# A change to a kernel

A Trainium2 kernel in raw Bass for eight cores. Each change is traced through the code before it is run; then its result is given, and at the end why.

## The inputs

From the reference program:

~~~python
D_MODEL = 1024
BATCH = 16
SEQ = 2048
DEPTH = 1
D_FF = 2816
N_HEADS = 8
QK_NOPE_DIM = 64
QK_ROPE_DIM = 32
QK_HEAD_DIM = QK_NOPE_DIM + QK_ROPE_DIM
V_HEAD_DIM = 64
Q_LORA_RANK = 384
KV_LORA_RANK = 256
CONV_DIM = 1024
CONV_WIDTH = 3
ROPE_THETA = 10000.0
Q_BLOCK = 128
NORM_EPS = 1e-6
ATTN_OUT_DIM = N_HEADS * V_HEAD_DIM
N_BRANCHES = 2
IN_SIZES = (Q_LORA_RANK, KV_LORA_RANK, QK_ROPE_DIM, CONV_DIM, CONV_DIM, CONV_DIM, D_MODEL, D_MODEL)
IN_DIM = sum(IN_SIZES)
IN_SPLITS = tuple(int(s) for s in np.cumsum(IN_SIZES)[:-1])
kernel_name = "hybrid_mla_shortconv_macaron_block"
def setup_inputs(seed: int = 0) -> dict:
    key = jax.random.key(seed)
    ks = jax.random.split(key, 32)
    def w(k, shape, fan_in):
        return jax.random.normal(k, shape, jnp.float32) * fan_in ** -0.5
    def gain(k, n):
        return 1.0 + 0.02 * jax.random.normal(k, (n,), jnp.float32)
    positions = jnp.broadcast_to(jnp.arange(SEQ, dtype=jnp.int32)[None, :], (BATCH, SEQ))
    return {
        "x": jax.random.normal(ks[0], (BATCH, SEQ, D_MODEL), jnp.float32),
        "positions": positions,
        "ffn1_norm": gain(ks[1], D_MODEL),
        "ffn1_w_gate": w(ks[2], (D_MODEL, D_FF), D_MODEL),
        "ffn1_w_up": w(ks[3], (D_MODEL, D_FF), D_MODEL),
        "ffn1_w_down": w(ks[4], (D_FF, D_MODEL), D_FF),
        "mix_norm": gain(ks[5], D_MODEL),
        "w_in": w(ks[6], (D_MODEL, IN_DIM), D_MODEL),
        "gate_bias": 0.01 * jax.random.normal(ks[7], (N_BRANCHES * D_MODEL,), jnp.float32),
        "q_a_norm": gain(ks[8], Q_LORA_RANK),
        "w_uq": w(ks[9], (Q_LORA_RANK, N_HEADS * QK_HEAD_DIM), Q_LORA_RANK),
        "kv_a_norm": gain(ks[10], KV_LORA_RANK),
        "w_uk": w(ks[11], (KV_LORA_RANK, N_HEADS * QK_NOPE_DIM), KV_LORA_RANK),
        "w_uv": w(ks[12], (KV_LORA_RANK, N_HEADS * V_HEAD_DIM), KV_LORA_RANK),
        "q_head_norm": gain(ks[13], QK_HEAD_DIM),
        "k_head_norm": gain(ks[14], QK_HEAD_DIM),
        "w_proj_attn": w(ks[15], (ATTN_OUT_DIM, D_MODEL), ATTN_OUT_DIM),
        "conv_w": w(ks[16], (CONV_WIDTH, CONV_DIM), CONV_WIDTH),
        "w_proj_conv": w(ks[17], (CONV_DIM, D_MODEL), CONV_DIM),
        "w_out": w(ks[18], (D_MODEL, D_MODEL), D_MODEL),
        "ffn2_norm": gain(ks[19], D_MODEL),
        "ffn2_w_gate": w(ks[20], (D_MODEL, D_FF), D_MODEL),
        "ffn2_w_up": w(ks[21], (D_MODEL, D_FF), D_MODEL),
        "ffn2_w_down": w(ks[22], (D_FF, D_MODEL), D_FF),
    }
~~~

## The kernel

This version passes the check below. Parts that the changes do not touch are left out, as marked.

~~~python
import math
import numpy as np
import concourse.bass as bass
import concourse.mybir as mybir
from concourse.bass_utils import run_bass_kernel_spmd
F32 = mybir.dt.float32
BF16 = mybir.dt.bfloat16
I32 = mybir.dt.int32
AF = mybir.ActivationFunctionType
ALU = mybir.AluOpType
AX = mybir.AxisListType
NCORES = 8
S = 2048
D = 1024
DFF = 2816
NH = 8
# ... lines 17 to 19 left out
TOK = 4096
G = 512
TPG = G // 128
NG = TOK // G
GPS = S // G
NTILE = TOK // 128
NFC = DFF // 128
NSB = TOK // 1024
# ... lines 28 to 32 left out
P_GKH = 152
P_TRI = 248
P_ID = 376
P_G0 = 504
NPAR = 512
# ... lines 38 to 46 stand in the diff
        self.w = None
# ... lines 48 to 55 stand in the diff
        self.ops = []
# ... lines 57 to 63 stand in the diff
            self.deps.append(d)
        return d
    def close(self):
        for d in self.deps:
# ... lines 68 to 78 left out
    def _flat(lst):
        out = []
        for d in lst:
            if isinstance(d, (list, tuple)):
                out.extend(Sched._flat(d))
            else:
                out.append(d)
        return out
    def op(self, eng, fns, cost, reads=(), writes=(), key=None, sem=None, byt=0, after=(), lat=0.0):
        o = Op()
        o.eng = eng
        o.fns = fns if isinstance(fns, list) else [fns]
# ... lines 91 to 98 stand in the diff
            if d.one:
                for q in d.r:
                    if q.eng != eng:
                        deps[q.n] = q
        for d in writes:
            for x in [d] + (d.al or []):
                if x.w is not None:
                    deps[x.w.n] = x.w
                for q in x.r:
                    deps[q.n] = q
        for q in after:
            deps[q.n] = q
        if sem is not None:
            q = self.last_on.get(sem)
            if q is not None:
                deps[q.n] = q
            self.last_on[sem] = o
        o.deps = list(deps.values())
        o.succ = []
        for q in o.deps:
            q.succ.append(o)
        for d in writes:
            d.w, d.r = o, []
        for d in reads:
            if not any(d is w_ for w_ in writes):
# ... lines 124 to 131 stand in the diff
        at = [0.0] * len(self.ops)
        seq = {e: [] for e in engs}
        ev = []
        for o in self.ops:
            if not o.deps:
# ... lines 137 to 142 stand in the diff
            t, kind, n = _pop(import_heap)
            if kind == 0:
                o = self.ops[n]
                _push(ready[o.eng], (o.key, n))
# ... lines 147 to 157 stand in the diff
                dma_free = max(dma_free, t + o.cost + 1.3) + o.byt / 300e3
                fin = dma_free + 0.7 + o.lat
            else:
# ... lines 161 to 166 stand in the diff
                gap = 0.12
                if q.eng == "pe":
                    gap = 0.0 if e == "pe" and o.sem is None else 0.3
                elif e == "pe":
# ... lines 171 to 178 left out
    def emit(self, end_sems):
        nc = self.nc
        hs = {e: nc.alloc_semaphore("e_" + e) for e in ("pe", "act", "dve", "pool")}
        for s_ in self.last_on:
            hs[s_] = nc.alloc_semaphore("d_" + s_)
# ... lines 184 to 191 left out
        every.sort(key=lambda o: o.st)
# ... lines 193 to 195 left out
        left = len(self.ops)
        while left:
            moved = False
            for e, lst in self.seq.items():
                while ptr[e] < len(lst) and all(q.n in done for q in lst[ptr[e]].deps):
# ... lines 201 to 205 left out
                    for q in sorted(o.deps, key=lambda q: -q.fin):
                        if q.eng == e == "pe" and q.sem is None:
                            continue
                        sn = q.sem or q.eng
# ... lines 210 to 217 left out
                    sn = o.sem or e
                    inc = 16 * len(o.fns) if o.sem else 1
# ... lines 220 to 225 left out
        for s_ in end_sems:
            prog["sp"].append((0, hs[s_], cnt[s_]))
        def run(e, lst):
            for it in lst:
                if it[0] == 0:
                    e.wait_ge(it[1], it[2])
                    continue
                o, h = it[1], it[2]
                if o.sem:
                    for f in o.fns:
                        f(e).then_inc(h, 16)
                else:
                    for f in o.fns[:-1]:
                        f(e)
                    o.fns[-1](e).then_inc(h, 1)
# ... lines 241 to 256 left out
def _push(h, x):
    h.append(x)
    i = len(h) - 1
    while i > 0:
        p = (i - 1) >> 1
        if h[p] <= x:
            break
        h[i] = h[p]
        i = p
    h[i] = x
def _pop(h):
    top = h[0]
    x = h.pop()
    n = len(h)
    if n:
        i = 0
        while True:
            c = 2 * i + 1
            if c >= n:
                break
            if c + 1 < n and h[c + 1] < h[c]:
                c += 1
            if x <= h[c]:
                break
            h[i] = h[c]
            i = c
        h[i] = x
    return top
# ... lines 285 to 297 left out
    for hf in range(2):
# ... lines 299 to 310 left out
def pack_weights(inp):
    f32 = np.float32
    def kt(w):
        w = np.asarray(w, f32)
        K, N = w.shape
# ... lines 316 to 330 left out
        lo, hi = c * 128, (c + 1) * 128
# ... lines 332 to 335 left out
    for hf in range(2):
# ... lines 337 to 346 left out
    par = np.zeros((128, NPAR), f32)
# ... lines 348 to 364 left out
def c_mm(*cols):
    return sum(max(n, 60) / 2400.0 + 0.0025 for n in cols)
def c_act(n, ptr=0):
    return 0.19 + 0.093 * ptr + n * 0.000833
def c_dve(n, rate=1.0):
    return (n / rate + 140) / 960.0
# ... lines 371 to 374 left out
def build_program():
    nc = bass.Bass("TRN2", target_bir_lowering=False)
    OFF, WTOT = plan_offsets()
    W2LO = OFF["lat"][0]
    W2TOT = WTOT - W2LO
    x_d = nc.dram_tensor("x", [TOK, D], F32, kind="ExternalInput").ap()
    pos_d = nc.dram_tensor("pos", [128, NTILE], I32, kind="ExternalInput").ap()
    par_d = nc.dram_tensor("par", [128, NPAR], F32, kind="ExternalInput").ap()
    gn_d = nc.dram_tensor("gn", [128, 3712], F32, kind="ExternalInput").ap()
    ws_d = nc.dram_tensor("ws", [128, WTOT], F32, kind="ExternalInput").ap()
    out_d = nc.dram_tensor("out", [TOK, D], F32, kind="ExternalOutput").ap()
    x1_d = nc.dram_tensor("x1", [TOK, D], F32, kind="Internal").ap()
    x2_d = nc.dram_tensor("x2", [TOK, D], F32, kind="Internal").ap()
# ... lines 388 to 390 left out
    w2_d = nc.dram_tensor("w2", [128, W2TOT], BF16, kind="Internal").ap()
    sc = Sched(nc)
# ... lines 393 to 408 left out
        buf = object()
# ... lines 410 to 413 left out
    par, mk = sb("par_sb", [128, P_TRI], F32)
# ... lines 415 to 425 left out
    latg, mk = sb("latg", [128, 640], F32)
# ... lines 427 to 430 left out
    d_negM = mk()
    mh, mk = sb("mh", [128, 16], F32)
    d_mh = mk()
    hb, mk = sb("hb", [128, 16], F32)
# ... lines 435 to 486 left out
    xn, d_xn = [], []
# ... lines 488 to 504 left out
    wl, mk = sb("wl", [128, 8, 672], BF16)
# ... lines 506 to 508 left out
    latn, mk = sb("latn", [128, 640], BF16)
    d_latn = mk()
    ssl, mk = sb("ssl", [128, 2, 4], F32)
    d_ssl = [mk(f"{i}", 16 * i, 16 * i + 16) for i in range(2)]
    rl, mk = sb("rl", [128, 2, 4], F32)
# ... lines 514 to 520 left out
    krb, mk = sb("krb", [128, 2, 32], F32)
# ... lines 522 to 529 left out
    hM, d_hM = [], []
# ... lines 531 to 536 left out
    qg, mk = sb("qg", [128, 768], F32)
    d_qg = mk()
    SQ, mk = sb("SQ", [128, 768], F32)
    d_SQ = mk()
# ... lines 541 to 544 left out
    ltT, d_ltT = [], []
# ... lines 546 to 551 left out
    kf, mk = sb("kf", [128, NH, 128], BF16)
    d_kf = mk()
    QT, d_QT = [], []
# ... lines 555 to 560 left out
    KT, d_KT, Vc, d_V = [], [], [], []
# ... lines 562 to 571 left out
    pt, d_pt = [], []
# ... lines 573 to 576 left out
    rec, mk = sb("rec", [128, G], F32)
    d_rec = [mk("0"), mk("1")]
    atT, d_at = [], []
# ... lines 580 to 586 left out
    ub, d_ub, zb, d_zb = [], [], [], []
# ... lines 588 to 601 left out
    cvT, mk = sb("cvT", [128, 8, G], BF16)
# ... lines 603 to 605 left out
    d_mg = [mk(f"{c}", c * 1024, c * 1024 + 1024) for c in range(8)]
    tg, d_tg = [], []
# ... lines 608 to 611 left out
    xm, d_xm = [], []
# ... lines 613 to 620 left out
    d_par0 = mk()
    idb, mk = sb("idb", [128, 128], BF16)
    d_id = mk()
# ... lines 624 to 629 left out
    tI, mk = sb("tI", [128, NTILE, 16], I32)
    d_tI = mk()
    pos_t, mk = sb("pos_sb", [128, NTILE], I32)
    d_pos = mk()
# ... lines 634 to 643 stand in the diff
    d_hm = [sc.dep(f"hm_{t}") for t in range(NTILE)]
    d_h2 = [sc.dep(f"h2_{t}") for t in range(NTILE)]
    d_w1 = [sc.dep(f"w1_{c}") for c in range(NFC)]
    sc.close()
    cnt = {"bk": 0, "gu": 0, "st": 0, "xin": 0, "xr": 0, "rng": 0, "sg": 0, "tg": 0, "pt": 0, "S": 0, "O": 0, "D": 0, "xm": 0}
    def nxt(k, n):
        v = cnt[k] % n
        cnt[k] += 1
        return v
    def dma(eng, sem, fn, byt, reads=(), writes=(), after=(), key=None, tr=False):
        cost = 0.6 if eng == "pool" else 1.4 if tr else 0.5
        return op(eng, fn, cost, reads, writes, key=key, sem=sem, byt=byt, after=after, lat=1.0 if tr else 0.0)
    def wload(eng, sem, name, dst, wr, lo=0, hi=None, key=None, after=()):
        o, f = OFF[name]
        hi = f if hi is None else hi
        return dma(eng, sem, lambda e: e.dma_start(out=dst, in_=ws_d[:, o + lo:o + hi]), 128 * (hi - lo) * 4,
                   writes=wr, key=key, after=after)
    d_w2 = {}
    def w2load(sem, name, dst, wr, lo=0, hi=None, key=None):
        o, f = OFF[name]
        hi = f if hi is None else hi
        a, b = o + lo - W2LO, o + hi - W2LO
        rd = [d for (x, y), d in d_w2.items() if x < b and a < y]
        return dma("pool", sem, lambda e: e.dma_start(out=dst, in_=w2_d[:, a:b]), 128 * (hi - lo) * 2,
                   reads=rd, writes=wr, key=key)
    def rsqrt(dst, d_dst, src, d_src, n, mul, key=None):
# ... lines 670 to 673 left out
    def norm(src, d_src, gain, d_gain, dst, d_dst, key=None):
# ... lines 675 to 686 left out
    sc.key = 250.0
# ... lines 688 to 724 left out
    def late(marks):
        dma("sp", "set4", lambda e: e.dma_start(out=latg[:], in_=gn_d[:, 3072:3712]), 327680, writes=[d_latg], after=[marks[0]])
        dma("sp", "set5", lambda e: e.dma_start(out=gain1[:], in_=gn_d[:, 1024:2048]), 524288, writes=[d_gain1], after=[marks[0]])
        dma("sp", "set6", lambda e: e.dma_start(out=gain2[:], in_=gn_d[:, 2048:3072]), 524288, writes=[d_gain2], after=[marks[0]])
    def ffn(f, base):
        F = FF[f]
# ... lines 731 to 736 stand in the diff
            tt = t
            src, d_src = (xin[t], [d_xin[t]]) if t < 3 else (xr[0], d_xr[0])
            i = t % NXI
            xls.append(dma("sp", f"x0_{t}", lambda e: e.dma_start(out=src[:], in_=x_d[t * 128:(t + 1) * 128, :]), 524288, writes=[d_src]))
            n = nxt("st", NST)
            ss_, rr_ = st_ss[:, n:n + 1], st_rr[:, n:n + 1]
            op("act", lambda e: e.activation(out=xn[i][:], in_=src[:], func=AF.Square, accum_out=ss_),
               c_act(1024) + 0.15, [d_src], [d_xn[i], d_ss[n]])
# ... lines 745 to 757 stand in the diff
                g = 2 * s + j
                sl = g % 3
                if f == 0:
                    for tt in range(TPG):
# ... lines 762 to 768 left out
                        xls.append(dma("sp", f"x0_{t}" if t < 6 else f"xin{i}", lambda e, t=t, src=src: e.dma_start(
                            out=src[:], in_=x_d[t * 128:(t + 1) * 128, :]), 524288, writes=[d_src],
                            after=[xls[t - 2]] if t in (4, 5) else []))
                        norm(src, d_src, gain0, d_gain0, xn[i], d_xn[i])
                        dma("sp", f"xn{i}", lambda e, sl=sl, tt=tt, i=i: e.dma_start_transpose(
                            out=hT[sl][:, :, tt * 128:(tt + 1) * 128], in_=xn[i][:]), 400000, tr=True,
                            reads=[d_xn[i]], writes=[d_hT[sl][tt]])
                else:
                    key(k0 - 50 + j * 4)
                    dma("sp", f"h2T{sl}", lambda e, g=g, sl=sl: e.dma_start_transpose(
                        out=hT[sl][:], in_=h2_d[g * G:(g + 1) * G, :]), 1600000, tr=True,
                        reads=d_h2[g * TPG:(g + 1) * TPG], writes=d_hT[sl])
            for c in range(NFC):
# ... lines 782 to 786 left out
                elif f == 0:
                    dma("pool", f"gu{i}", lambda e, c=c, flat=flat: e.dma_start(out=flat, in_=w1_d[c]), 524288,
                        reads=[d_w1[c]], writes=[d_gu[i]])
# ... lines 790 to 792 left out
                if s == 0 and (c in (4, 7, 10, 13, 16, 19)):
# ... lines 794 to 798 left out
                    if f == 0:
                        wload("pool", f"wd{kk}", "0wd", dst, d_wd[ka:kb_], ka * 1024, kb_ * 1024, after=[marks[c - 4]])
                    else:
                        w2load(f"wd{kk}", "1wd", dst, d_wd[ka:kb_], ka * 1024, kb_ * 1024)
# ... lines 803 to 819 stand in the diff
                    dma("act", f"w1s{c % 4}", lambda e, c=c, flat=flat: e.dma_start(out=w1_d[c], in_=flat), 524288,
# ... lines 821 to 827 stand in the diff
                key(k0 + 300 + tt * 10)
                i = nxt("xr", 3)
                src, rd = (x_d, []) if f == 0 else (x2_d, [d_x2[t]])
                aft = [marks[s * NFC + min(NFC - 1, 14 + tt)]]
# ... lines 832 to 845 stand in the diff
                    q = t % 2
                    norm(xr[i], d_xr[i], gain1, d_gain1, ho[q], d_ho[q])
                    dma("sp", f"hms{q}", lambda e, t=t, q=q: e.dma_start(out=hm_d[t * 128:(t + 1) * 128, :], in_=ho[q][:]),
                        262144, reads=[d_ho[q]], writes=[d_hm[t]])
                else:
                    dma("sp", f"out{i}", lambda e, t=t, i=i: e.dma_start(out=out_d[t * 128:(t + 1) * 128, :], in_=xr[i][:]),
# ... lines 852 to 865 stand in the diff
    w2load("wl", "lat", wl[:].rearrange("p k n -> p (k n)"), [d_wl])
    w2load("wu", "uqkv", wu[:], [d_wu])
    sc.key = LB + 220
    wqv = wu[:, 0:2304].rearrange("p (k n) -> p k n", k=3)
    wkv = wu[:, 2304:4352].rearrange("p (k n) -> p k n", k=2)
# ... lines 871 to 874 left out
    def qkv(g):
        gi, sl = g % GPS, g % 2
        kb = MB + g * 100 - 160 if g else LB + 250
        sc.key = kb - 10
        dma("sp", f"hM{sl}", lambda e: e.dma_start_transpose(out=hM[sl][:], in_=hm_d[g * G:(g + 1) * G, :]), 1600000, tr=True,
            reads=d_hm[g * TPG:(g + 1) * TPG], writes=[d_hM[sl]])
        for tt in range(TPG):
            p = tt % 2
            t = g * TPG + tt
# ... lines 884 to 912 stand in the diff
            cs, sn = cosT[:, t, :], sinT[:, t, :]
            kv_ = krb[:, p, :].rearrange("p (a f) -> p a f", a=2)
            ka_, kc_ = kra[:].rearrange("p (a f) -> p a f", a=2), krc[:].rearrange("p (a f) -> p a f", a=2)
            op("pool", lambda e, kv_=kv_, ka_=ka_, cs=cs: e.tensor_tensor(out=ka_, in0=kv_, in1=cs[:, None, :].broadcast_to([128, 2, 16]),
                                                                         op=ALU.mult), c_pool(32), [d_krb[p], d_cos], [d_kra])
            op("pool", lambda e, kv_=kv_, kc_=kc_, sn=sn: e.tensor_tensor(out=kc_, in0=kv_, in1=sn[:, None, :].broadcast_to([128, 2, 16]),
                                                                         op=ALU.mult), c_pool(32), [d_krb[p], d_sin], [d_krc])
            op("pool", lambda e, p=p: e.tensor_tensor(out=kbr[:, p, 0:16], in0=kra[:, 0:16], in1=krc[:, 16:32], op=ALU.subtract),
               c_pool(16), [d_kra, d_krc], [d_kbr[p]])
# ... lines 922 to 945 stand in the diff
            op("pool", lambda e, p=p: e.tensor_scalar(out=ssh[:, p, 8:16], in0=ssh[:, p, 8:16], scalar1=ssl[:, p, 2:3], scalar2=None,
                                                      op0=ALU.add), 0.6, [d_sshk[p], d_ssl[p]], [d_sshk[p]])
            rsqrt(rh[:, p, 8:16], d_rhk[p], ssh[:, p, 8:16], d_sshk[p], 8, 1.0 / DQK)
            qv = qg[:].rearrange("p (h d) -> p h d", h=8)
# ... lines 950 to 954 left out
            op("dve", lambda e, q4=q4, b4=b4, sn=sn: e.tensor_tensor(out=b4, in0=q4, in1=sn[:, None, None, :].broadcast_to([128, 8, 2, 16]),
                                                                    op=ALU.mult), c_dve(256), [d_qg, d_sin], [d_rpb])
            op("dve", lambda e, q4=q4, a4=a4, b4=b4: e.tensor_tensor(out=q4[:, :, 0, :], in0=a4[:, :, 0, :], in1=b4[:, :, 1, :],
                                                                    op=ALU.subtract), c_dve(128), [d_rpa, d_rpb], [d_qg])
            op("dve", lambda e, q4=q4, a4=a4, b4=b4: e.tensor_tensor(out=q4[:, :, 1, :], in0=a4[:, :, 1, :], in1=b4[:, :, 0, :],
# ... lines 960 to 966 stand in the diff
                                                      in1=rh[:, p, 8:16, None].broadcast_to([128, 8, 32]), op=ALU.mult),
               c_pool(256), [d_kbr[p], d_rhk[p], d_kf], [d_kf])
            dma("sp", f"qT{g % 2}{tt}", lambda e, tt=tt: e.dma_start_transpose(
# ... lines 970 to 973 left out
    def attn(g):
        qb, ql = g % GPS, g % 2
        nkt = 4 * qb + 4
# ... lines 977 to 1049 stand in the diff
            sc.key = MB + g * 100 + 45 + c * 5
# ... lines 1051 to 1063 stand in the diff
               c_pool(512), [d_tg[two[0]], d_tg[two[1]]], [d_mg[c]])
    def outp(g):
        sc.key = MB + g * 100 + 90
        W = []
        for hf in range(2):
            W.append([wpiece(f"wo{hf}{j}") for j in range(4)])
        for tt in range(TPG):
            t = g * TPG + tt
            i = nxt("xm", 2)
            sc.key = MB + g * 100 + 91 + tt
# ... lines 1074 to 1098 stand in the diff
    return nc, WTOT, sc
_CACHE = {}
def kernel(**inputs):
    x = np.asarray(inputs["x"], np.float32)
# ... lines 1103 to 1105 left out
    nc, WTOT, sc = _CACHE["nc"]
    ws = pack_weights(inputs)
    assert ws.shape == (128, WTOT), (ws.shape, WTOT)
    par, gn = pack_params(inputs)
    in_maps = []
    for c in range(NCORES):
        xc = np.ascontiguousarray(x[2 * c:2 * c + 2].reshape(TOK, D))
# ... lines 1113 to 1117 left out
~~~

## The check

Each version is built for the chip and then run in the instruction-level simulator with its race detector on. The run must end, and the outputs must be finite and agree with the reference within bounds. A version can fail by a data race, a semaphore race, a deadlock, NaN or inf, wrong values, a read of memory that it has not written, or a refusal by the build. The simulator fills memory that was never written with NaN and refuses most reads of bytes that still belong to an earlier tile. The race detector takes semaphore waits and drains, with what follows from them, as order. Queue order serves between TensorE's matmuls and transposes, except in the row-tile case below; on another engine it does not order a compute instruction's write after an earlier compute instruction's read, whatever the distance. It also counts as data races, when nothing orders them, two engines on one PSUM bank and 32-partition quadrant, reads included; two matmuls from different row tiles of one tiling mode into one bank and quadrant; and two Pool instructions in which different Q7 cores both read or both write the same 16 partitions, the cores being counted from each operand's start partition. A wait on an engine's compute instruction covers its earlier compute instructions. Most reads of SBUF or PSUM bytes last written under another tensor's name are refused, padding included.

## Change 1, to the kernel above

~~~diff
--- before.py
+++ after.py
@@ -38,9 +38,11 @@
 RING = 8
 NGU = 7
 NXI = 3
-NO = 2
+SB = (0, 1, 2, 3, 4, 5)
+OB = (0, 1, 2, 3, 4, 5)
+DB = (0, 1, 2, 3, 4, 5)
 class Dep:
-    __slots__ = ("name", "lo", "hi", "w", "r", "al", "buf", "one")
+    __slots__ = ("name", "lo", "hi", "w", "r", "al", "buf", "one", "slot")
     def __init__(self, name, lo=0, hi=0, buf=None):
         self.name = name
         self.lo, self.hi, self.buf = lo, hi, buf
@@ -48,8 +50,22 @@
         self.r = []
         self.al = None
         self.one = False
+        self.slot = None
+class Slot:
+    __slots__ = ("cands", "idx", "n", "left", "first", "ops", "deps")
+    def __init__(self, cands, n):
+        self.cands, self.n = cands, n
+        self.idx = None
+        self.left = 0
+        self.first = None
+        self.ops = []
+        self.deps = []
+        for _ in range(n):
+            d = Dep("bank")
+            d.one, d.slot = True, self
+            self.deps.append(d)
 class Op:
-    __slots__ = ("eng", "fns", "cost", "key", "deps", "succ", "sem", "byt", "idx", "val", "clk", "n", "fin", "st", "lat")
+    __slots__ = ("slots", "alloc", "eng", "fns", "cost", "key", "deps", "succ", "sem", "byt", "idx", "val", "clk", "n", "fin", "st", "lat")
 class Sched:
     def __init__(self, nc):
         self.nc = nc
@@ -57,7 +73,12 @@
         self.deps = []
         self.sems = {}
         self.last_on = {}
+        self.slots = []
         self.key = 0.0
+    def slot(self, cands, n=1):
+        sl = Slot(cands, n)
+        self.slots.append(sl)
+        return sl
     def dep(self, name, lo=None, hi=None, buf=None):
         d = Dep(name, lo, hi, buf)
         if lo is not None:
@@ -91,8 +112,20 @@
         o.cost, o.key = cost, (self.key if key is None else key)
         o.sem, o.byt, o.lat = sem, byt, lat
         o.n = len(self.ops)
+        o.slots, o.alloc = [], None
         reads, writes = self._flat(reads), self._flat(writes)
         deps = {}
+        for d in reads + writes:
+            if d.slot is not None and d.slot not in o.slots:
+                o.slots.append(d.slot)
+                d.slot.left += 1
+                d.slot.ops.append(o)
+                if d.slot.first is None:
+                    d.slot.first = o
+                    assert o.alloc is None and eng == "pe"
+                    o.alloc = d.slot
+                else:
+                    deps[d.slot.first.n] = d.slot.first
         for d in reads:
             if d.w is not None:
                 deps[d.w.n] = d.w
@@ -124,8 +157,15 @@
                 d.r.append(o)
         self.ops.append(o)
         return o
+    def users(self, *deps):
+        out = []
+        for d in self._flat(deps):
+            for x in [d] + (d.al or []):
+                out += ([x.w] if x.w is not None else []) + x.r
+        return out
     def order(self):
         engs = ("pe", "act", "dve", "pool", "sp")
+        sl_no = {id(sl): i for i, sl in enumerate(self.slots)}
         ready = {e: [] for e in engs}
         free = {e: 0.0 for e in engs}
         need = [len(o.deps) for o in self.ops]
@@ -137,6 +177,8 @@
                 ev.append((0.0, 0, o.n))
         ev.sort()
         dma_free = 0.0
+        owner = [None] * 8
+        last = [[] for _ in range(8)]
         import_heap = ev
         n_done = 0
         while import_heap:
@@ -147,11 +189,37 @@
                 if free[o.eng] <= t:
                     _push(import_heap, (t, 1, engs.index(o.eng)))
                 continue
+            if kind == 2:
+                sl = self.slots[n]
+                for b in range(sl.idx, sl.idx + sl.n):
+                    owner[b] = None
+                    last[b] = sl.ops
+                _push(import_heap, (t, 1, 0))
+                continue
             e = engs[n]
             if free[e] > t or not ready[e]:
                 continue
-            _, m = _pop(ready[e])
-            o = self.ops[m]
+            back, o = [], None
+            while ready[e]:
+                it = _pop(ready[e])
+                o = self.ops[it[1]]
+                if o.alloc is None:
+                    break
+                sl = o.alloc
+                ok = [b for b in sl.cands if all(owner[b + q] is None for q in range(sl.n))]
+                if ok:
+                    b = min(ok, key=lambda b: max([q.fin for x in range(sl.n) for q in last[b + x]] or [0.0]))
+                    sl.idx = b
+                    for q in range(sl.n):
+                        owner[b + q] = sl
+                        o.deps += [x for x in last[b + q] if x not in o.deps]
+                    break
+                back.append(it)
+                o = None
+            for it in back:
+                _push(ready[e], it)
+            if o is None:
+                continue
             o.st = t
             free[e] = t + o.cost
             if o.sem is not None:
@@ -161,6 +229,10 @@
                 fin = t + o.cost + o.lat
             o.fin = fin
             seq[e].append(o)
+            for sl in o.slots:
+                sl.left -= 1
+                if not sl.left:
+                    _push(import_heap, (max(x.fin for x in sl.ops) + 0.25, 2, sl_no[id(sl)]))
             n_done += 1
             _push(import_heap, (free[e], 1, n))
             for q in o.succ:
@@ -634,10 +706,8 @@
     posf, mk = sb("posf", [128, NTILE], F32)
     d_posf = mk()
     pb = [nc.alloc_psum_tensor(f"pb{i}", [128, 1024], F32) for i in range(4)]
-    d_bk = [sc.dep(f"bank{i}") for i in range(8)]
-    for d in d_bk:
-        d.one = True
-    def bank(i):
+    def bank(sl, h=0):
+        i = sl.idx + h
         return pb[i // 2][:, (i % 2) * 512:(i % 2) * 512 + 512]
     d_x1 = [sc.dep(f"x1_{t}") for t in range(NTILE)]
     d_x2 = [sc.dep(f"x2_{t}") for t in range(NTILE)]
@@ -731,6 +801,10 @@
         gu, d_gu, hT, d_hT, sg, d_sg = F["gu"], F["d_gu"], F["hT"], F["d_hT"], F["sg"], F["d_sg"]
         actT, d_act, wd, d_wd, xr, d_xr = F["actT"], F["d_act"], F["wd"], F["d_wd"], F["xr"], F["d_xr"]
         marks, xls = [], []
+        def fb(s, down=False):
+            if f == 0 and s == NSB - 1 and down:
+                return sc.slot(range(4))
+            return sc.slot(range(8))
         def key(v):
             sc.key = base + v
         def first(t):
@@ -745,13 +819,13 @@
             rsqrt(rr_, d_rr[n], ss_, d_ss[n], 1, 1.0 / D)
             op("dve", lambda e: e.tensor_scalar(out=xn[i][:], in0=src[:], scalar1=rr_, scalar2=None, op0=ALU.mult),
                c_dve(1024, 1.2), [d_src, d_rr[n]], [d_xn[i]])
-            b = 6 + tt % 2
-            tv = bank(b).bitcast(BF16).rearrange("p (k m) -> p k m", k=8)
-            op("pe", [lambda e, k=k: e.transpose(out=tv[:, k, :], in_=xn[i][:, k * 128:(k + 1) * 128], identity=idb[:]) for k in range(8)],
-               1.6, [d_xn[i], d_id], [d_bk[b]])
-            op("dve", lambda e: e.tensor_tensor(out=hT[0][:, :, tt * 128:(tt + 1) * 128], in0=tv,
+            b = sc.slot(range(8))
+            tv = lambda: bank(b).bitcast(BF16).rearrange("p (k m) -> p k m", k=8)
+            op("pe", [lambda e, k=k: e.transpose(out=tv()[:, k, :], in_=xn[i][:, k * 128:(k + 1) * 128], identity=idb[:]) for k in range(8)],
+               1.6, [d_xn[i], d_id], b.deps)
+            op("dve", lambda e: e.tensor_tensor(out=hT[0][:, :, tt * 128:(tt + 1) * 128], in0=tv(),
                                                 in1=par0[:, 256:264, None].broadcast_to([128, 8, 128]), op=ALU.mult),
-               c_dve(1024), [d_bk[b], d_par0], [d_hT[0][tt]])
+               c_dve(1024), [b.deps, d_par0], [d_hT[0][tt]])
         for s in range(NSB):
             k0 = s * 1000.0
             for j in range(2):
@@ -803,17 +877,17 @@
                 for j in range(2):
                     sl = (2 * s + j) % 3
                     key(k0 + c * 10 + j * 4)
-                    bg, bu = nxt("bk", 8), nxt("bk", 8)
+                    bg, bu = fb(s), fb(s)
                     for a, b in ((0, bg), (1, bu)):
                         op("pe", [lambda e, k=k, a=a, b=b, i=i, sl=sl: e.matmul(
                             bank(b), lhsT=gu[i][:, a, k, :], rhs=hT[sl][:, k, :], start=(k == 0), stop=(k == 7)) for k in range(8)],
-                           c_mm(*[512] * 8), [d_gu[i], d_hT[sl]], [d_bk[b]])
-                    q = nxt("sg", 3)
+                           c_mm(*[512] * 8), [d_gu[i], d_hT[sl]], b.deps)
+                    q = j
                     op("act", lambda e, q=q, bg=bg: e.activation(out=sg[q][:], in_=bank(bg), func=AF.Silu), c_act(512),
-                       [d_bk[bg]], [d_sg[q]])
+                       bg.deps, [d_sg[q]])
                     m = op("dve", lambda e, q=q, bu=bu, c=c, j=j: e.tensor_tensor(out=actT[:, j, c, :], in0=sg[q][:], in1=bank(bu),
                                                                                  op=ALU.mult),
-                           c_dve(512), [d_sg[q], d_bk[bu]], [d_act[c][j]])
+                           c_dve(512), [d_sg[q], bu.deps], [d_act[c][j]])
                 marks.append(m)
                 if f == 0 and s == 0:
                     key(k0 + c * 10 + 1)
@@ -821,7 +895,6 @@
                         reads=[d_gu[i]], writes=[d_w1[c]], after=[m] if c < NGU else [])
                 if f == 0 and len(marks) == 1:
                     late(marks)
-            nb = 4 if f == 0 and s == NSB - 1 else 8
             for tt in range(8):
                 t = s * 8 + tt
                 j, u = tt // 4, tt % 4
@@ -832,14 +905,14 @@
                 dma("sp", f"xr{i}", lambda e, t=t, i=i, src=src: e.dma_start(out=xr[i][:], in_=src[t * 128:(t + 1) * 128, :]),
                     524288, reads=rd, writes=d_xr[i], after=aft)
                 for hf in range(2):
-                    b = nxt("bk", nb)
+                    b = fb(s, True)
                     op("pe", [lambda e, k=k, b=b, hf=hf, j=j, u=u: e.matmul(
                         bank(b), lhsT=actT[:, j, k, u * 128:(u + 1) * 128], rhs=wd[:, k, hf * 512:(hf + 1) * 512],
                         start=(k == 0), stop=(k == NFC - 1)) for k in range(NFC)],
-                       c_mm(*[512] * NFC), [d_wd, [d_act[k][j] for k in range(NFC)]], [d_bk[b]])
+                       c_mm(*[512] * NFC), [d_wd, [d_act[k][j] for k in range(NFC)]], b.deps)
                     op("dve", lambda e, i=i, b=b, hf=hf: e.scalar_tensor_tensor(
                         out=xr[i][:, hf * 512:(hf + 1) * 512], in0=bank(b), scalar=0.5, in1=xr[i][:, hf * 512:(hf + 1) * 512],
-                        op0=ALU.mult, op1=ALU.add), c_dve(512), [d_bk[b], d_xr[i][hf]], [d_xr[i][hf]])
+                        op0=ALU.mult, op1=ALU.add), c_dve(512), [b.deps, d_xr[i][hf]], [d_xr[i][hf]])
                 if f == 0:
                     dma("sp", f"x1s{i}", lambda e, t=t, i=i: e.dma_start(out=x1_d[t * 128:(t + 1) * 128, :], in_=xr[i][:]),
                         524288, reads=d_xr[i], writes=[d_x1[t]])
@@ -852,14 +925,16 @@
                         524288, reads=d_xr[i], writes=[])
         return marks
     marks = ffn(0, 100.0)
-    n_cast = 60
-    step = (W2TOT + n_cast - 1) // n_cast
-    for q in range(n_cast):
-        a, b = q * step, min(W2TOT, (q + 1) * step)
-        d = sc.dep(f"w2_{q}")
-        d_w2[(a, b)] = d
-        dma("pool", f"cast{q % 4}", lambda e, a=a, b=b: e.dma_start(out=w2_d[:, a:b], in_=ws_d[:, W2LO + a:W2LO + b]),
-            128 * (b - a) * 4, writes=[d], after=[marks[24 + q]], key=-10.0)
+    def casts(lo, hi, n, marks):
+        step = (hi - lo + n - 1) // n
+        for q in range(n):
+            a, b = lo + q * step, min(hi, lo + (q + 1) * step)
+            d = sc.dep(f"w2_{lo}_{q}")
+            d_w2[(a, b)] = d
+            dma("pool", f"cast{q % 4}", lambda e, a=a, b=b: e.dma_start(out=w2_d[:, a:b], in_=ws_d[:, W2LO + a:W2LO + b]),
+                128 * (b - a) * 4, writes=[d], after=[marks[q]], key=-10.0)
+    SPLIT = OFF["1gu0"][0] - W2LO
+    casts(0, SPLIT, 32, marks[23:87:2])
     MB = 10000.0
     LB = 100.0 + (NSB - 1) * 1000.0
     sc.key = LB - 20
@@ -884,29 +959,29 @@
             st = gi * TPG + tt
             tsl = slice(tt * 128, (tt + 1) * 128)
             sc.key = kb + tt * 10
-            pa = 2 if g == 0 and p else 3
-            A, B = bank(2 * pa), bank(2 * pa + 1)
-            dA, dB = d_bk[2 * pa], d_bk[2 * pa + 1]
-            pair = pb[pa][:].rearrange("p (b x) -> p b x", b=2)
-            op("pe", [lambda e, k=k, tsl=tsl, A=A: e.matmul(A[:, 0:384], lhsT=hM[sl][:, k, tsl], rhs=wl[:, k, 0:384],
+            qs = sc.slot((6, 4) if g == 0 else (6,), 2)
+            A, B = lambda qs=qs: bank(qs), lambda qs=qs: bank(qs, 1)
+            dA, dB = qs.deps
+            pair = lambda qs=qs: pb[qs.idx // 2][:].rearrange("p (b x) -> p b x", b=2)
+            op("pe", [lambda e, k=k, tsl=tsl, A=A: e.matmul(A()[:, 0:384], lhsT=hM[sl][:, k, tsl], rhs=wl[:, k, 0:384],
                                                        start=(k == 0), stop=(k == 7)) for k in range(8)],
                c_mm(*[384] * 8), [d_wl, d_hM[sl]], [dA])
-            op("pe", [lambda e, k=k, tsl=tsl, B=B: e.matmul(B[:, 0:288], lhsT=hM[sl][:, k, tsl], rhs=wl[:, k, 384:672],
+            op("pe", [lambda e, k=k, tsl=tsl, B=B: e.matmul(B()[:, 0:288], lhsT=hM[sl][:, k, tsl], rhs=wl[:, k, 384:672],
                                                        start=(k == 0), stop=(k == 7)) for k in range(8)],
                c_mm(*[288] * 8), [d_wl, d_hM[sl]], [dB])
-            op("act", lambda e, p=p, A=A: e.activation(out=SQ[:, 0:384], in_=A[:, 0:384], func=AF.Square,
+            op("act", lambda e, p=p, A=A: e.activation(out=SQ[:, 0:384], in_=A()[:, 0:384], func=AF.Square,
                                                   scale=math.sqrt(float(KVL) / QL), accum_out=ssl[:, p, 0:1]),
                c_act(384) + 0.15, [dA], [d_SQ, d_ssl[p]])
-            op("act", lambda e, p=p, B=B: e.activation(out=SQ[:, 0:256], in_=B[:, 0:256], func=AF.Square, accum_out=ssl[:, p, 1:2]),
+            op("act", lambda e, p=p, B=B: e.activation(out=SQ[:, 0:256], in_=B()[:, 0:256], func=AF.Square, accum_out=ssl[:, p, 1:2]),
                c_act(256) + 0.15, [dB], [d_SQ, d_ssl[p]])
-            op("act", lambda e, p=p, B=B: e.activation(out=SQ[:, 0:32], in_=B[:, 256:288], func=AF.Square, accum_out=ssl[:, p, 2:3]),
+            op("act", lambda e, p=p, B=B: e.activation(out=SQ[:, 0:32], in_=B()[:, 256:288], func=AF.Square, accum_out=ssl[:, p, 2:3]),
                c_act(32) + 0.15, [dB], [d_SQ, d_ssl[p]])
-            op("dve", lambda e, p=p, B=B: e.tensor_tensor(out=krb[:, p, :], in0=B[:, 256:288], in1=par[:, P_GKH + 64:P_GKH + 96], op=ALU.mult),
+            op("dve", lambda e, p=p, B=B: e.tensor_tensor(out=krb[:, p, :], in0=B()[:, 256:288], in1=par[:, P_GKH + 64:P_GKH + 96], op=ALU.mult),
                c_dve(32), [dB, d_par], [d_krb[p]])
             rsqrt(rl[:, p, 0:2], d_rl[p], ssl[:, p, 0:2], d_ssl[p], 2, 1.0 / KVL)
-            op("dve", lambda e, p=p, A=A: e.scalar_tensor_tensor(out=latn[:, 0:384], in0=A[:, 0:384], scalar=rl[:, p, 0:1], in1=latg[:, 0:384],
+            op("dve", lambda e, p=p, A=A: e.scalar_tensor_tensor(out=latn[:, 0:384], in0=A()[:, 0:384], scalar=rl[:, p, 0:1], in1=latg[:, 0:384],
                                                             op0=ALU.mult, op1=ALU.mult), c_dve(384), [dA, d_rl[p], d_latg], [d_latn])
-            op("dve", lambda e, p=p, B=B: e.scalar_tensor_tensor(out=latn[:, 384:640], in0=B[:, 0:256], scalar=rl[:, p, 1:2], in1=latg[:, 384:640],
+            op("dve", lambda e, p=p, B=B: e.scalar_tensor_tensor(out=latn[:, 384:640], in0=B()[:, 0:256], scalar=rl[:, p, 1:2], in1=latg[:, 384:640],
                                                             op0=ALU.mult, op1=ALU.mult), c_dve(256), [dB, d_rl[p], d_latg, d_latn], [d_latn])
             dma("sp", f"ltT{p}", lambda e, p=p: e.dma_start_transpose(out=ltT[p][:], in_=latn[:]), 200000, tr=True,
                 reads=[d_latn], writes=[d_ltT[p]])
@@ -922,24 +997,24 @@
             op("pool", lambda e, p=p: e.tensor_tensor(out=kbr[:, p, 16:32], in0=kra[:, 16:32], in1=krc[:, 0:16], op=ALU.add),
                c_pool(16), [d_kra, d_krc, d_kbr[p]], [d_kbr[p]])
             for b_, d_, lo in ((A, dA, 0), (B, dB, 384)):
-                op("pe", [lambda e, j=j, p=p, b_=b_, lo=lo: e.matmul(b_[:, 0:384], lhsT=ltT[p][:, j, :], rhs=wqv[:, j, lo:lo + 384],
+                op("pe", [lambda e, j=j, p=p, b_=b_, lo=lo: e.matmul(b_()[:, 0:384], lhsT=ltT[p][:, j, :], rhs=wqv[:, j, lo:lo + 384],
                                                                      start=(j == 0), stop=(j == 2)) for j in range(3)],
                    c_mm(*[384] * 3), [d_wu, d_ltT[p]], [d_])
-            pq = pair[:, :, 0:384].rearrange("p b (h d) -> p b h d", h=4)
-            op("act", lambda e, pq=pq: e.activation(out=SQ[:].rearrange("p (b h d) -> p b h d", b=2, h=4), in_=pq, func=AF.Square),
+            pq = lambda pair=pair: pair()[:, :, 0:384].rearrange("p b (h d) -> p b h d", h=4)
+            op("act", lambda e, pq=pq: e.activation(out=SQ[:].rearrange("p (b h d) -> p b h d", b=2, h=4), in_=pq(), func=AF.Square),
                c_act(768), [dA, dB], [d_SQ])
-            op("dve", lambda e, pq=pq: e.tensor_tensor(out=qg[:].rearrange("p (b h d) -> p b h d", b=2, h=4), in0=pq,
+            op("dve", lambda e, pq=pq: e.tensor_tensor(out=qg[:].rearrange("p (b h d) -> p b h d", b=2, h=4), in0=pq(),
                                                        in1=gG[:, None, None, :].broadcast_to([128, 2, 4, 96]), op=ALU.mult),
                c_dve(768), [dA, dB, d_gG], [d_qg])
             op("dve", lambda e, p=p: e.tensor_reduce(out=ssh[:, p, 0:8], in_=SQ[:].rearrange("p (h d) -> p h d", h=8), axis=AX.X,
                                                      op=ALU.add), c_dve(768), [d_SQ], [d_sshq[p]])
             rsqrt(rh[:, p, 0:8], d_rhq[p], ssh[:, p, 0:8], d_sshq[p], 8, 1.0 / DQK)
             for b_, d_, lo in ((A, dA, 0), (B, dB, 512)):
-                op("pe", [lambda e, j=j, p=p, b_=b_, lo=lo: e.matmul(b_, lhsT=ltT[p][:, 3 + j, :], rhs=wkv[:, j, lo:lo + 512],
+                op("pe", [lambda e, j=j, p=p, b_=b_, lo=lo: e.matmul(b_(), lhsT=ltT[p][:, 3 + j, :], rhs=wkv[:, j, lo:lo + 512],
                                                                      start=(j == 0), stop=(j == 1)) for j in range(2)],
                    c_mm(512, 512), [d_wu, d_ltT[p]], [d_])
-            op("act", lambda e, A=A: e.activation(out=SQ[:, 0:512], in_=A, func=AF.Square), c_act(512), [dA], [d_SQ])
-            op("act", lambda e, st=st, B=B: e.activation(out=Vc[st // 4][:, st % 4, :, 0:3:2, :], in_=B.rearrange("p (a b d) -> p a b d", a=4, b=2),
+            op("act", lambda e, A=A: e.activation(out=SQ[:, 0:512], in_=A(), func=AF.Square), c_act(512), [dA], [d_SQ])
+            op("act", lambda e, st=st, B=B: e.activation(out=Vc[st // 4][:, st % 4, :, 0:3:2, :], in_=B().rearrange("p (a b d) -> p a b d", a=4, b=2),
                                                     func=AF.Copy), c_act(512), [dB], [d_V[st]])
             op("dve", lambda e, p=p: e.tensor_reduce(out=ssh[:, p, 8:16], in_=SQ[:, 0:512].rearrange("p (h d) -> p h d", h=8), axis=AX.X,
                                                      op=ALU.add), c_dve(512), [d_SQ], [d_sshk[p]])
@@ -960,7 +1035,7 @@
                                                                     op=ALU.add), c_dve(128), [d_rpa, d_rpb, d_qg], [d_qg])
             op("dve", lambda e, qv=qv, p=p: e.tensor_tensor(out=qf[:, :, 0:96], in0=qv, in1=rh[:, p, 0:8, None].broadcast_to([128, 8, 96]),
                                                             op=ALU.mult), c_dve(768), [d_qg, d_rhq[p]], [d_qf])
-            op("dve", lambda e, p=p, A=A: e.tensor_tensor(out=kf[:, :, 0:64], in0=A.rearrange("p (h d) -> p h d", h=8),
+            op("dve", lambda e, p=p, A=A: e.tensor_tensor(out=kf[:, :, 0:64], in0=A().rearrange("p (h d) -> p h d", h=8),
                                                      in1=rh[:, p, 8:16, None].broadcast_to([128, 8, 64]), op=ALU.mult),
                c_dve(512), [dA, d_rhk[p]], [d_kf])
             op("pool", lambda e, p=p: e.tensor_tensor(out=kf[:, :, 64:96], in0=kbr[:, p, None, :].broadcast_to([128, 8, 32]),
@@ -977,73 +1052,74 @@
         for h in range(NH):
             sc.key = MB + g * 100 - 95 + h
             lo = 0 if h % 2 == 0 else 64
-            ob = 2 + nxt("O", NO)
-            O, dO = bank(ob), d_bk[ob]
+            ob = sc.slot(OB)
+            O, dO = lambda ob=ob: bank(ob), ob.deps
             for kt in range(nkt):
                 j0 = max(0, kt - 4 * qb)
                 c0, n = j0 * 128, 512 - j0 * 128
-                s_ = nxt("S", 2)
+                s_ = sc.slot(SB)
+                i = nxt("pt", 4)
                 op("pe", lambda e, h=h, kt=kt, j0=j0, n=n, s_=s_: e.matmul(
                     bank(s_)[:, 0:n].rearrange("p (a b) -> p a b", b=128), lhsT=KT[kt // 4][0:96, kt % 4, h, :],
                     rhs=QT[ql][0:96, j0:4, h, :], start=True, stop=True),
-                   c_mm(n), [d_KT[kt], d_QT[ql][j0:]], [d_bk[s_]])
-                i = nxt("pt", 4)
+                   c_mm(n), [d_KT[kt], d_QT[ql][j0:]], s_.deps, after=sc.users(d_pt[i]))
                 op("act", lambda e, i=i, s_=s_, n=n: e.activation(out=pt[i][:, 0:n], in_=bank(s_)[:, 0:n], func=AF.Exp, scale=scl, bias=negM[:]),
-                   c_act(n, 0.6), [d_bk[s_], d_negM], d_pt[i])
+                   c_act(n, 0.6), [s_.deps, d_negM], d_pt[i])
                 if kt >= 4 * qb:
                     op("pool", lambda e, i=i: e.tensor_tensor(out=pt[i][:, 0:128], in0=pt[i][:, 0:128], in1=trib[:], op=ALU.mult),
                        c_pool(128), [d_pt[i][0], d_tri], [d_pt[i][0]])
                 op("pe", lambda e, i=i, h=h, kt=kt, c0=c0, n=n, lo=lo, O=O: e.matmul(
-                    O[:, c0:512], lhsT=Vc[kt // 4][:, kt % 4, h // 2, :, :].rearrange("p a d -> p (a d)")[:, lo:lo + 128], rhs=pt[i][:, 0:n],
+                    O()[:, c0:512], lhsT=Vc[kt // 4][:, kt % 4, h // 2, :, :].rearrange("p a d -> p (a d)")[:, lo:lo + 128], rhs=pt[i][:, 0:n],
                     start=(kt == 0), stop=(kt == nkt - 1), skip_group_check=True),
                    c_mm(n), [d_V[kt], d_pt[i]], [dO])
             dn, p_ = 64 - lo, slice(lo, lo + 64)
             dr, d16 = d_rec[h % 2], d_r16[h % 2]
-            op("dve", lambda e, p_=p_, dn=dn, O=O: e.transpose(out=rec[p_, :], in_=O[dn:dn + 64, :]), c_dve(512), [dO], [dr])
+            op("dve", lambda e, p_=p_, dn=dn, O=O: e.transpose(out=rec[p_, :], in_=O()[dn:dn + 64, :]), c_dve(512), [dO], [dr])
             op("dve", lambda e, p_=p_: e.reciprocal(out=r16[p_, :], in_=rec[p_, :].rearrange("p (b i) -> p b i", i=32)[:, :, 0]),
                0.26, [dr], [d16])
             op("dve", lambda e, p_=p_: e.transpose(out=rec[p_, :].rearrange("p (b i) -> p b i", i=32),
                                                    in_=r16[p_, :, None].broadcast_to([64, 16, 32])), c_dve(512), [d16], [dr])
-            op("dve", lambda e, p_=p_, h=h, O=O: e.tensor_tensor(out=atT[ql][p_, h // 2, :], in0=O[p_, :], in1=rec[p_, :],
+            op("dve", lambda e, p_=p_, h=h, O=O: e.tensor_tensor(out=atT[ql][p_, h // 2, :], in0=O()[p_, :], in1=rec[p_, :],
                                                                  op=ALU.mult), c_dve(512), [dO, dr], [d_at[ql][h // 2][h % 2]])
     def wpiece(name):
         i = nxt("rng", RING)
         o, f = OFF[name]
         w2load(f"rng{i}", name, rng[i][:, 0:f], [d_rng[i]])
         return rng[i], d_rng[i]
-    def dmm(name, K, rhs, reads):
+    def dmm(name, K, rhs, reads, into=(), then=None):
         w, dw = wpiece(name)
-        b = 2 + NO + nxt("D", 4 - NO)
+        b = sc.slot(DB)
         wv = w[:, 0:K * 128].rearrange("p (k m) -> p k m", k=K)
         op("pe", [lambda e, k=k: e.matmul(bank(b), lhsT=wv[:, k, :], rhs=rhs(k), start=(k == 0), stop=(k == K - 1)) for k in range(K)],
-           c_mm(*[512] * K), [dw, reads], [d_bk[b]])
-        return bank(b), d_bk[b]
+           c_mm(*[512] * K), [dw, reads], b.deps, after=sc.users(into) + ([then.first] if then else []))
+        return b, b.deps
     def conv(g):
         gi, sl = g % GPS, g % 2
         for c in range(8):
             sc.key = MB + g * 100 + c * 5
             q = c % 2
             hr = lambda k: hM[sl][:, k, :]
-            px, dpx = dmm(f"xc{c}", 8, hr, d_hM[sl])
-            op("act", lambda e, px=px, q=q: e.activation(out=zb[q][:], in_=px, func=AF.Copy), c_act(512), [dpx], [d_zb[q]])
-            pc_, dpc = dmm(f"gc{c}", 8, hr, d_hM[sl])
+            px, dpx = dmm(f"xc{c}", 8, hr, d_hM[sl], d_zb[q])
+            op("act", lambda e, px=px, q=q: e.activation(out=zb[q][:], in_=bank(px), func=AF.Copy), c_act(512), [dpx], [d_zb[q]])
+            pc_, dpc = dmm(f"gc{c}", 8, hr, d_hM[sl], then=px)
             if gi == 0:
                 op("pool", lambda e, q=q: e.memset(ub[q][:, 0:2], 0.0), 0.15, writes=[d_ub[q][0]])
             else:
                 op("pool", lambda e, q=q, c=c: e.tensor_copy(out=ub[q][:, 0:2], in_=carry[:, c, :]), 0.15, [d_carry[c]], [d_ub[q][0]])
-            op("dve", lambda e, pc_=pc_, q=q: e.tensor_tensor(out=ub[q][:, 2:514], in0=pc_, in1=zb[q][:], op=ALU.mult), c_dve(512),
+            op("dve", lambda e, pc_=pc_, q=q: e.tensor_tensor(out=ub[q][:, 2:514], in0=bank(pc_), in1=zb[q][:], op=ALU.mult), c_dve(512),
                [dpc, d_zb[q]], [d_ub[q][1]])
             op("pool", lambda e, q=q, c=c: e.tensor_copy(out=carry[:, c, :], in_=ub[q][:, 512:514]), 0.15, [d_ub[q][1]], [d_carry[c]])
             w0 = P_CW + c * 3
-            pg, dpg = dmm(f"gb{c}", 8, hr, d_hM[sl])
+            pg, dpg = dmm(f"gb{c}", 8, hr, d_hM[sl], then=pc_)
             op("dve", lambda e, q=q, w0=w0: e.tensor_scalar(out=zb[q][:], in0=ub[q][:, 0:512], scalar1=par[:, w0:w0 + 1], scalar2=None,
                                                             op0=ALU.mult), c_dve(512, 2), [d_ub[q], d_par], [d_zb[q]])
             for k_ in (1, 2):
                 op("dve", lambda e, q=q, k_=k_, w0=w0: e.scalar_tensor_tensor(
                     out=zb[q][:], in0=ub[q][:, k_:k_ + 512], scalar=par[:, w0 + k_:w0 + k_ + 1], in1=zb[q][:], op0=ALU.mult, op1=ALU.add),
                    c_dve(512), [d_ub[q], d_par, d_zb[q]], [d_zb[q]])
-            op("dve", lambda e, pg=pg, q=q, c=c: e.tensor_tensor(out=cvT[:, c, :], in0=pg, in1=zb[q][:], op=ALU.mult), c_dve(512),
+            m = op("dve", lambda e, pg=pg, q=q, c=c: e.tensor_tensor(out=cvT[:, c, :], in0=bank(pg), in1=zb[q][:], op=ALU.mult), c_dve(512),
                [dpg, d_zb[q]], [d_cv[c]])
+            marks2.append(m)
     def merge(g):
         sl, ql = g % 2, g % 2
         for c in range(8):
@@ -1051,13 +1127,13 @@
             hr = lambda k: hM[sl][:, k, :]
             two = []
             for n, yk, rhs, rd in (("sb", 8, lambda k: cvT[:, k, :], d_cv), ("sa", 4, lambda k: atT[ql][:, k, :], d_at[ql])):
-                ps, dps = dmm(f"{n}{c}", 8, hr, d_hM[sl])
                 q = nxt("tg", 3)
+                ps, dps = dmm(f"{n}{c}", 8, hr, d_hM[sl], d_tg[q])
                 col = c if n == "sa" else 8 + c
-                op("act", lambda e, ps=ps, q=q, col=col: e.activation(out=tg[q][:], in_=ps, func=AF.Tanh, scale=0.5, bias=hb[:, col:col + 1]),
+                op("act", lambda e, ps=ps, q=q, col=col: e.activation(out=tg[q][:], in_=bank(ps), func=AF.Tanh, scale=0.5, bias=hb[:, col:col + 1]),
                    c_act(512, 1), [dps, d_hb], [d_tg[q]])
-                py, dpy = dmm(f"y{n[1]}{c}", yk, rhs, rd)
-                op("dve", lambda e, py=py, q=q: e.scalar_tensor_tensor(out=tg[q][:], in0=tg[q][:], scalar=1.0, in1=py, op0=ALU.add,
+                py, dpy = dmm(f"y{n[1]}{c}", yk, rhs, rd, then=ps)
+                op("dve", lambda e, py=py, q=q: e.scalar_tensor_tensor(out=tg[q][:], in0=tg[q][:], scalar=1.0, in1=bank(py), op0=ALU.add,
                                                                       op1=ALU.mult), c_dve(512), [dpy, d_tg[q]], [d_tg[q]])
                 two.append(q)
             op("pool", lambda e, c=c, a=two[0], b=two[1]: e.tensor_tensor(out=mg[:, c, :], in0=tg[a][:], in1=tg[b][:], op=ALU.add),
@@ -1074,25 +1150,27 @@
             dma("sp", f"xm{i}", lambda e, t=t, i=i: e.dma_start(out=xm[i][:], in_=x1_d[t * 128:(t + 1) * 128, :]), 524288,
                 reads=[d_x1[t]], writes=d_xm[i])
             for hf in range(2):
-                b = 2 + NO + nxt("D", 4 - NO)
+                b = sc.slot(DB)
                 op("pe", [lambda e, k=k, tt=tt, hf=hf, b=b: e.matmul(
                     bank(b), lhsT=mg[:, k, tt * 128:(tt + 1) * 128],
                     rhs=W[hf][k // 2][0][:, (k % 2) * 512:(k % 2) * 512 + 512], start=(k == 0), stop=(k == 7)) for k in range(8)],
-                   c_mm(*[512] * 8), [[w[1] for w in W[hf]], d_mg], [d_bk[b]])
+                   c_mm(*[512] * 8), [[w[1] for w in W[hf]], d_mg], b.deps)
                 op("dve", lambda e, i=i, b=b, hf=hf: e.scalar_tensor_tensor(
                     out=xm[i][:, hf * 512:(hf + 1) * 512], in0=bank(b), scalar=0.5, in1=xm[i][:, hf * 512:(hf + 1) * 512],
-                    op0=ALU.mult, op1=ALU.add), c_dve(512), [d_bk[b], d_xm[i][hf]], [d_xm[i][hf]])
+                    op0=ALU.mult, op1=ALU.add), c_dve(512), [b.deps, d_xm[i][hf]], [d_xm[i][hf]])
             dma("sp", f"x2s{i}", lambda e, t=t, i=i: e.dma_start(out=x2_d[t * 128:(t + 1) * 128, :], in_=xm[i][:]), 524288,
                 reads=d_xm[i], writes=[d_x2[t]])
             norm(xm[i], d_xm[i], gain2, d_gain2, hq, d_hq)
             dma("sp", "h2s", lambda e, t=t: e.dma_start(out=h2_d[t * 128:(t + 1) * 128, :], in_=hq[:]), 262144,
                 reads=[d_hq], writes=[d_h2[t]])
+    marks2 = []
     for g in range(NG):
         qkv(g)
         attn(g)
         conv(g)
         merge(g)
         outp(g)
+    casts(SPLIT, W2TOT, 32, marks2[0:64:2])
     ffn(1, 20000.0)
     sc.order()
     sc.emit([f"out{i}" for i in range(3)])
~~~

### Trace

1. The hunks, in order.
 - `NO` goes. `SB`, `OB` and `DB` all name banks 0-5.
 - `Slot` is a PSUM claim of n neighbouring banks, with one `Dep` per bank. `op` registers users of a slot, and the first user must be on PE.
 - `users` lists the writers and readers of buffers, aliases included.
 - `order` picks the bank when the PE op is scheduled. Event kind 2 frees it.
 - `bank(sl, h)` resolves late.
 - FFN uses one-bank slots out of 0-7; the last `down` of f=0 uses 0-3. `sg` is indexed by j.
 - The w2 casts split in two: 32 after marks of FFN 0 and 32 after `marks2`.
 - qkv takes a pair at 6, or at 6 or 4 for g=0. attn, `dmm` and outp take slots out of 0-5; the S matmul of attn and `dmm` have `after` edges.

2. Late binding: does any instruction builder read `sl.idx` before it is set? `tv()`, `A()`, `B()`, `pair()` and `pq()` are now calls inside lambdas. `bank(px)` and `bank(b)` also stand inside lambdas. The default arguments `px=px`, `qs=qs`, `O=O` and `b=b` bind the object of that trip. `A, B = lambda qs=qs: bank(qs), lambda qs=qs: bank(qs, 1)` parses as two lambdas. `sc.order()` runs before `sc.emit`. Closed.

3. Shapes of lists: `b.deps`, `dpx` and `dO` are lists, and `_flat` opens them. `dA, dB = qs.deps` has n=2. The pair index gives `pb[3]` for idx 6 and `pb[2]` for idx 4; `bank(qs, 1)` is bank 7 or 5, the second half of the same tensor.

4. Reuse of a bank. Take slot X (silu gate) in bank 0: its ops are the PE group and the ACT read. Each bumps `left`. On the last one scheduled, kind 2 is pushed at the maximum `fin` + 0.25, and there `last[b] = sl.ops`. The next PE claimant executes `o.deps += [x for x in last[b + q] ...]`, so it waits on the ACT or DVE reader. PE-to-PE needs no semaphore here, since the pages give TensorE matmuls program order and every stationary operand starts at partition 0, so there is only one row tile. Later PE writes of a slot, such as O at kt=1, depend on `d.slot.first` and on the last writer. Readers depend on the writer. No user of the new slot can precede the claim.

5. ACT and DVE on one bank: the qkv bank B is read by ACT (two squares) and DVE (krb, latn). `d.one` is True on slot deps, so the clause `if d.one: for q in d.r: if q.eng != eng` still orders readers of different engines. In the `pq` reads both deps are named. In FFN, bg has only ACT and bu only DVE. Closed.

6. Heap mechanics: a blocked PE op goes to `back` and is returned to `ready`. If nothing else is found, `continue` leaves PE idle. The release pushes `(t, 1, 0)`, and engs[0] is "pe", so PE is retried. If PE is busy then, its own `(free[e], 1, n)` retries. The added deps are finished ops, so `need` stays right and the emitted order is acyclic.

7. Can slots block each other in attn? O is claimed at kt=0 and held to the `atT` multiply. S is held to the exp, which writes `pt[i]`. The S matmul has `after=sc.users(d_pt[i])`, so the pt buffer is free before S claims a bank, and exp can always run. At most four S are outstanding. Could O claims of attn(g) pile up on an `atT[ql]` still needed by merge(g-2)? qkv(g) loads `hM[sl]` only after the `sa7` matmul of merge(g-2) has read it. Then `ya7`, with a lower key than attn(g), needs only its weights and a bank, and qkv(g) plus its transposes still lie ahead of the first S of attn(g). The `rec` chain needs only DVE. Closed on time, with structure behind it.

8. The conv trips: px claims after the users of `zb[q]`, which include the `cvT` multiply of c-2. pc_ claims after px, and pg after pc_. pg waits to write `cvT[c]`, read by the `yb` matmuls of merge(g-1). Could conv(g) hold banks that merge(g-1) needs? The weight ring has 8 pieces in program order, and outp(g-1) takes eight (`wo00`..`wo13`). `xc0` of g reuses the piece of `wo00`, whose reader needs all of `d_mg`. So merge(g-1) is complete first. In merge, `q = nxt("tg", 3)` comes before `dmm`, whose users edge covers the Pool add of the earlier c. Closed.

9. FFN boundary, the weaker place. Gates of s+1 have no `after` edge. The bu multiply writes `actT[j][c]`, which the downs of s read. If ten gate groups ran first, the held banks would be bu(0,0), bu(0,1) and both banks of (1,0), (1,1) and (2,0): eight, and no down could claim one. How long may a down be unready? Down tt=0 needs `act[21][0]`, produced during the two j=1 groups of c=21 (2 x 1.73 µs), and `wd`. Its key k0+300 beats k0+1000. Ten groups take about 17 µs; after the last group readiness lags by about nothing for j=0, and j=1 is ready before tt=4. `wd` is requested after marks[0] to marks[15], six chunks ahead at about 7 µs each. The modelled DMA queue is heavy in s=0 but is fed in issue order, and the `gu` loads of s=1 wait behind the same queue. No lock follows.

10. FFN 1 against the end of the mixer: gates at key 20000 may fill PE gaps and claim any of 0-7, while `sg` or `actT` may alias mixer buffers. The lines that set the addresses are left out, so neither a lock nor its absence can be shown. Mixer PE work has the lower keys and wins each free bank whenever it is ready.

11. `sg[j]`: ACT c+1 waits on the DVE read through `d_sg[q]`. Trips alternate 0, 1; index 2 is unused. Closed.

12. Casts: `marks[23:87:2]` is 32 entries of 88; `marks2` has 64 and `[0:64:2]` gives 32. The mixer w2 columns are 5376 + 4352 + 24576 + 28672 + 8192 = 71168, and 71168/32 = 2224; FFN 1 has 67584, and 67584/32 = 2112. No piece is empty if the layout is mixer first, then `1gu0`; `plan_offsets` is left out. `w2load` finds casts at call time: the mixer pieces are registered by the first call, and those of FFN 1 before `ffn(1, ...)`. The four `cast` semaphores stay chained by `last_on`, so no two DMAs share one in flight.

13. Step 9 corrected in one point: xr does not gate the down matmul, only the DVE add that frees the bank. The xr loads depend on stores and on `marks`, never on a later bank, so those banks return.

14. Weighing: ordering of banks is complete through `last[b]`, `d.slot.first`, the writer and reader edges and `d.one`, and values do not change. The only open risk is a scheduling lock at FFN boundaries through aliases that are not printed. The riskiest new access is a bank's next PE write after ACT and DVE readers; `o.deps += [x for x in last[b + q] if x not in o.deps]` closes it. The forecast is a pass.

Verdict before the run: it passes the check (chance of passing: 75 in 100).

### Result

The version passed the check. It also gave the right result on a Trainium2 chip.

## Why change 1 passed

A near version failed with a data race:

~~~text
PsumBankConflict: PSUM bank conflict (core 0): Activation READ(pb3) and the earlier PE WRITE(pb3) both use PSUM bank 7, partitions 0-31, and nothing orders them: the earlier instruction is PE instruction #3940 and engine Activation is only synchronized with PE instructions through #3920.
Prior Instruction I-4604 :  PE Matmult out=[dt.float32@pb3_set+512:[[1024, 128], [1, 288]]] in=[dt.bfloat16@wl_104_set+2400:[[5376, 128], [1, 288]], dt.bfloat16@hM0_115_set+1792:[[4096, 128], [1, 128]]] start_tensor_calc=False stop_tensor_calc=False tile_size=(128, 128) tile_position=(0, 0) 
[cut]
~~~

From that version to this one:

~~~diff
--- before.py
+++ after.py
@@ -125,4 +125,6 @@
                     assert o.alloc is None and eng == "pe"
                     o.alloc = d.slot
+                else:
+                    deps[d.slot.first.n] = d.slot.first
         for d in reads:
             if d.w is not None:
~~~

The weak place is a slot of two banks. In `qkv` the first PE op names `dA` and becomes `slot.first`. The next names only `dB`, which has no writer yet. Only `deps[d.slot.first.n] = d.slot.first` ties it to the claim. The claiming op gets the former owner's ops through `o.deps += [x for x in last[b + q] ...]` for both banks, and since the B group then follows it on PE, those waits cover bank 7 too.

Without the `else`, `order` can find A blocked, put it in `back`, and pop B, whose `o.alloc` is None, before the slot has a bank. B then carries no wait for the former owner. The address is resolved only at emit, so nothing complains.

The message fits. The PE write is to bank 7 with 288 columns. Offset 2400 = 3*672 + 384 and hM0 offset 1792 = 3*512 + 256, so it is k=3 of the B group at tt=2 of an even g. The Activation read is likely a former owner's; the message does not name its op. That PE must be ordered against Activation within one bank and quadrant is the check's rule, and the Trainium skill's PSUM page states the hazard too. The two added lines are the whole difference between the versions.

The trace in hindsight. The forecast was right. Step 4 decided it, with "depend on `d.slot.first`" and "No user of the new slot can precede the claim", but its example was one-bank O; the first PE write to bank B of the pair was never traced against the claim.

Step 14 is false in "`o.deps += [x for x in last[b + q] if x not in o.deps]` closes it": the near version keeps that line and still races, and the `else` edge is needed as well.

Step 13 is false in "Step 9 corrected in one point": step 9 says nothing of `xr`.

Step 9's "No lock follows" rests on modelled times, and steps 10 and 12 lean on left-out addresses and `plan_offsets`. The pass settles those doubts for this build. The other counts hold: 88 marks, 71168 and 67584 columns, eight held banks.

To carry over. When PSUM banks are chosen while ops are being scheduled, check that every user of a multi-bank claim, above all the first op on its second bank, has an edge to the claiming op that carries the waits for the former owner.
